# A change to a kernel

A Trainium2 kernel in raw Bass. Each change is traced through the code before it is run; then its result is given, and at the end why.

## The inputs

From the reference program:

~~~python
D_MODEL = 2048
BATCH = 1
SEQ = 256
DEPTH = 2
GRID_W = 64
CTX_LEN = 256
D_MIX = D_MODEL
D_CONV = D_MIX // 4
D_ATTN = D_MIX // 2
D_POOL = D_MIX // 4
N_HEADS = 8
V_DIM = D_ATTN // N_HEADS
QK_DIM = V_DIM // 2
ATTN_SCALE = QK_DIM ** -0.5
Q_BLOCK = 128
CONV_W = 3
POOL_WINDOWS = (2, 4, 8, 16)
N_POOL_GROUPS = 4
POOL_GROUP = D_POOL // N_POOL_GROUPS
ROPE_THETA = 10000.0
LN_EPS = 1e-5
RMS_EPS = 1e-5
DEEPNORM_ALPHA = (2 * DEPTH) ** 0.25
DEEPNORM_BETA = (8 * DEPTH) ** -0.25
SPLIT_SIZES = (D_CONV, D_CONV, D_CONV, D_CONV, D_ATTN, D_ATTN, D_ATTN, D_ATTN, D_POOL, D_POOL)
SPLIT_POINTS = tuple(int(s) for s in np.cumsum(SPLIT_SIZES)[:-1])
D_IN = sum(SPLIT_SIZES)
ATT_K_OFF = 4 * D_CONV + D_ATTN
ATT_V_END = 4 * D_CONV + 3 * D_ATTN
DEPTH_2 = 1
HEAD_DIM = 128
N_HEADS_MOBA = D_MODEL // (2 * HEAD_DIM)
N_HEADS_FOX = D_MODEL // (2 * HEAD_DIM)
MOBA_WIDTH = N_HEADS_MOBA * HEAD_DIM
FOX_WIDTH = N_HEADS_FOX * HEAD_DIM
MOBA_BLOCK = 256
MOBA_TOPK = 3
def setup_inputs(seed=0):
    out = dict(first_inputs(seed))
    for name, value in second_inputs(seed + 1).items():
        if name != "x":
            out[name + "_2"] = value
    return out
def setup_inputs(seed=0):
    import zlib
    import numpy as np
    out = dict(_drawn_inputs(seed))
    spreads = {}
    factors = {'ctx': 2.933,
     'b_mod': 5.718,
     'lam_q1': 8.0,
     'lam_k1': 8.0,
     'lam_q2': 8.0,
     'lam_k2': 8.0,
     'subln_g': 8.0,
     'pool_scale': 8.0,
     'norm_mix_g_2': 5.645,
     'norm_mlp_g_2': 3.241,
     'norm_final_g_2': 2.764}
    for name, (base, spread) in spreads.items():
        noise = np.random.default_rng([zlib.crc32(name.encode()), seed]).standard_normal(out[name].shape)
        drawn = base * np.exp(spread * noise) if base else spread * noise
        out[name] = __import__('jax').numpy.asarray(drawn.astype(out[name].dtype))
    for name, factor in factors.items():
        out[name] = (out[name] * factor).astype(out[name].dtype)
    return out
~~~

## The kernel

This version passes the check below. Parts that the changes do not touch are left out, as marked.

~~~python
import math
from contextlib import ExitStack
import numpy as np
import concourse.bass as bass
from concourse import mybir
F32 = mybir.dt.float32
F32R = mybir.dt.float32r
ALU = mybir.AluOpType
ACT = mybir.ActivationFunctionType
AX = mybir.AxisListType.X
P = 128
D = 2048
TOK = 256
WIDE = 2 * TOK
# ... lines 15 to 17 left out
QK = 64
# ... lines 19 to 22 left out
DIFF_SCALE = QK ** -0.5
# ... lines 24 to 29 left out
SQUARE = 32
# ... lines 31 to 81 left out
class InOrder:
    def __init__(self, engine, own):
        self.engine, self.own, self.base, self.count, self.last = engine, own, 0, 0, None
    def inc_own(self, instruction):
        instruction.then_inc(self.own, 1)
        self.count += 1
        self.last = (self.own, self.base + self.count)
    def inc(self, instruction, semaphore, value):
        instruction.then_inc(semaphore, 1)
        self.last = (semaphore, value)
    def wait_own(self):
        self.engine.wait_ge(*self.last)
    def enter_loop(self, i, steps):
        self.outer = (self.base, self.count, steps)
        self.base, self.count = self.base + self.count + i * steps, 0
        self.last = (self.own, self.base)
    def leave_loop(self, turns):
        base, count, steps = self.outer
        assert self.count == steps, f"the body takes {self.count} steps, not {steps}"
        self.base, self.count = base, count + turns * steps
        self.last = (self.own, self.base + self.count)
class Unit:
    def __init__(self, first, i=0, per=0, j=0):
# ... lines 105 to 109 left out
        place = weight_place(start)
# ... lines 111 to 113 left out
        self.bank = 0 if start < PAIRS else start % 2
# ... lines 115 to 121 left out
        return self
    def early(self, n):
        return self.fixed is not None and self.fixed < n
def two_blocks(nc, stream, tokens, cond, vectors, lam_in, pool_w, w_forget, rope, squares, tables, final_gain, out):
    ctx = ExitStack()
    with ctx:
        at = [16512]
        def place(name, shape, dtype=F32, offset=None):
            here = at[0] if offset is None else offset
            if offset is None:
                at[0] += -(-4 * int(np.prod(shape)) // 32) * 32
                assert at[0] <= nc.sbuf_usable_end, (name, at[0] - nc.sbuf_usable_end)
            return nc.alloc_sbuf_tensor_at(name, [P, *shape], dtype, offset=here)
        def sem(name):
            return ctx.enter_context(nc.semaphore(name))
        raw = place("raw", [RAW_SLOTS, UNIT])
        w_hi = place("w_hi", [SPLIT_SLOTS, HALF], F32R)
        w_lo = place("w_lo", [SPLIT_SLOTS, HALF], F32R)
        x_at = at[0]
        x = place("x", [KT, 2, WIDE], F32R)
        xs = place("xs", [KT, 2, TOK], F32R, x_at)
        gates = place("gates", [2 * KT, TOK], F32, x_at + 4 * KT * WIDE)
        out2_x = place("out2_x", [2, KT, TOK], F32R, x_at + 4 * KT * WIDE)
        mlp_x = place("mlp_x", [KT, 2, TOK], F32R, x_at)
        hidden = place("hidden", [KT, 2, TOK], F32R, x_at + 4 * KT * WIDE)
        res = place("res", [KT, WIDE])
        z = place("z", [2, WIDE])
# ... lines 149 to 161 stand in the diff
        se = place("se", [WIDE])
        shared_at = at[0]
        conv_in = place("conv_in", [2, TOK + 2])
        pad_a = place("pad_a", [2, TOK + 16])
        pad_b = place("pad_b", [2, TOK + 16])
        rope_sb = place("rope_sb", [2, TOK])
        shared_end = at[0]
        ident = place("ident", [P])
        mean_w = place("mean_w", [P])
        pool_sb = place("pool_sb", [P])
        vec = place("vec", [VEC_WIDTH])
        mod = place("mod", [LAYERS * NMOD, 2])
        cond_sb = place("cond_sb", [KT, 2])
        cond_e = place("cond_e", [KT, 2])
        cond_x = place("cond_x", [KT, SQUARE + 2 * (SHARE - 1)])
        chooser = place("chooser", [2 * SHARE])
        gate_ones = place("gate_ones", [SQUARE + 2 * (SHARE - 1)])
        tiny = place("tiny", [64])
        table_sb = place("table_sb", [5, TOK], F32, shared_at)
        wf_raw = place("wf_raw", [KT, HEADS], F32, shared_at + 5120)
        wf_hi = place("wf_hi", [KT, HEADS], F32R, shared_at + 5632)
        wf_lo = place("wf_lo", [KT, HEADS], F32R, shared_at + 6144)
        log_f = place("log_f", [2], F32, shared_at + 6656)
        cum_f = place("cum_f", [2], F32, shared_at + 6688)
        log_b = place("log_b", [2, P], F32, shared_at + 6848)
        assert shared_at + 6848 + 1024 <= shared_end
        def vcol(name, i):
# ... lines 189 to 248 left out
                return res[:, HEADS + h:HEADS + h + n, P * t:P * (t + 1)]
            return res[:, bass.ds(4 + 2 * h + t // 2, n, step=2), TOK + P * (t % 2):TOK + P * (t % 2 + 1)]
        def v2_rows(c, p, t):
            return res[:, HEADS * c + p, TOK + P * t:TOK + P * (t + 1)]
        banks = [ctx.enter_context(nc.psum_tensor(f"bank{n}", [P, WIDE], F32)) for n in range(8)]
        gemm_bank, att = banks[0:2], banks[2:8]
        v_banks = [[att[2:6], [*att[0:2], gemm_bank[1], att[2]]], [[*att[3:6], gemm_bank[1]], att[0:4]]]
        gate_acc = [work[:, 0, :], work[:, 1, :], a_t[:, 0, :], se[:, :]]
        mean_at = [att[1][:, :], att[2][:, 0:TOK]]
        stats_at = [att[2], att[4]]
        last_stats = rstd_at = att[0]
        v2_banks = [att[4:6], gemm_bank, [att[0], att[2]], att[4:6]]
        raw_full = [sem(f"raw_full{n}") for n in range(RAW_SLOTS)]
        hi_done = sem("hi_done")
        lo_done = sem("lo_done")
        mod_mm = sem("mod_mm")
        gate_used = sem("gate_used")
        gate_sum = sem("gate_sum")
        modz_full = sem("modz_full")
        mod_sum = sem("mod_sum")
        mod_done = sem("mod_done")
        half_used = sem("half_used")
        z_full = sem("z_full")
        z_used = sem("z_used")
        z_sum = sem("z_sum")
        se_full = sem("se_full")
        h_full = sem("h_full")
        h_odd = sem("h_odd")
# ... lines 277 to 283 stand in the diff
        exp_done = sem("exp_done")
        a_full = sem("a_full")
        t_done = sem("t_done")
        at_full = sem("at_full")
        v_out = sem("v_out")
        ot_used = sem("ot_used")
        o_done = sem("o_done")
        ss_full = sem("ss_full")
        rs_full = sem("rs_full")
        o_full = sem("o_full")
        ot_done = sem("ot_done")
        pool_d = sem("pool_d")
        pool_mm = sem("pool_mm")
        pool_w_in = sem("pool_w_in")
        xres_in = [sem(f"xres_in{n}") for n in range(2)]
        pivot_done = sem("pivot_done")
        sum_full = sem("sum_full")
        mu_done = sem("mu_done")
        var_full = sem("var_full")
        cen_done = sem("cen_done")
        csq_full = sem("csq_full")
        csq_used = sem("csq_used")
        sq_full = sem("sq_full")
        sq_used = sem("sq_used")
        lnx_done = sem("lnx_done")
        scaled = sem("scaled")
        mean_full = sem("mean_full")
        most_done = sem("most_done")
# ... lines 312 to 355 left out
        def qk_count(l, h, kind):
            return 2 * (HEADS * l + h) + int(kind == "k") + 1
# ... lines 358 to 360 left out
        def in_slots(l):
            found = []
            for p in range(HEADS // 2):
                for s, (kind, half) in enumerate(IN_SLOTS):
# ... lines 365 to 399 left out
        def _(pool):
            own = InOrder(pool, pool_own)
            own.inc_own(pool.memset(pad_a[:], 0.0))
            def windows(l, g):
# ... lines 404 to 411 left out
                for edge in (slice(0, 8), slice(TOK + 8, TOK + 16)):
# ... lines 413 to 435 left out
                own.inc(pool.tensor_tensor(row, dst[:, 0:n, 8:8 + TOK], row, ALU.subtract), pool_d, done + 1)
# ... lines 437 to 482 left out
        def _(act):
# ... lines 484 to 487 left out
            def round_half(unit, g):
# ... lines 489 to 492 left out
                own.inc(act.activation(w_hi[:, 2 * unit.parity + g, :],
                                          raw[:, unit.slot, g * HALF:(g + 1) * HALF], ACT.Copy),
                           hi_done, 2 * unit.number + g + 1)
            def take(unit, gain=None):
# ... lines 497 to 501 left out
                source = gemm_bank[unit.bank]
                if gain is None:
                    last = act.activation(z[:, unit.bank, :], source[:, :], ACT.Copy)
                else:
                    for s in range(2):
                        cols = slice(TOK * s, TOK * (s + 1))
                        last = act.activation(z[:, unit.bank, cols], source[:, cols], ACT.Copy,
# ... lines 509 to 513 left out
            def take_v(l, group, rows, used):
                act.wait_ge(half_used, used)
                for t in rows:
                    bank = v_banks[l][group][t]
                    if group == 0:
                        last = act.activation(v_heads(l, 0, 4, t), bank[:, :].rearrange("p (h d) -> p h d", h=4), ACT.Copy)
                    else:
                        for n in range(2):
                            last = act.activation(v_heads(l, 4 + 2 * n, 2, t),
                                                  bank[:, TOK * n:TOK * (n + 1)].rearrange("p (h d) -> p h d", h=2), ACT.Copy)
# ... lines 524 to 541 left out
            def slot(unit, gate=None, wide=True, after=None, last=False, gain=None, between=None, late=False, chain=None,
                     target=None):
# ... lines 544 to 550 left out
                if gate is not None:
                    if wide:
# ... lines 553 to 555 left out
                    t = WIDE if wide else TOK
                    own.inc(act.activation(se[:, 0:t] if target is None else target, z[:, unit.bank, 0:t], ACT.Tanh, scale=0.5),
# ... lines 558 to 562 left out
            def take_mod(turn, b, row):
                act.wait_ge(mod_mm, mods_before(turn + 1))
                t = 2 * P if turn < KT else WIDE
                own.inc(act.activation(z[:, row, 0:t], gemm_bank[b][:, 0:t], ACT.Copy), modz_full, turn + 1)
            def round_even(k):
# ... lines 568 to 570 left out
                for s in range(2):
                    cols = slice(TOK * s, TOK * (s + 1))
                    last = act.activation(h_tmp[0][:, cols], res[:, k, cols], ACT.Identity,
# ... lines 574 to 576 left out
                act.activation(x[:, k, 0, :], h_tmp[0], ACT.Copy).then_inc(xhi_done, 1)
            act.wait_ge(cond_in, 16)
            act.activation(cond_e[:], cond_sb[:], ACT.Exp, scale=-1.0).then_inc(cond_exp, 1)
            for k in range(KT):
# ... lines 581 to 588 left out
                else:
                    act.wait_ge(h_odd, k // 2 + 1)
                    act.activation(x[:, k, 0, :], h_tmp[1], ACT.Copy).then_inc(xhi_done, 1)
# ... lines 592 to 596 left out
            def softmax(count, t_list):
                for n, t in enumerate(t_list):
                    act.wait_ge(top_done, count + n + 1)
# ... lines 600 to 602 left out
                    own.inc(last, exp_done, count + n + 1)
            def scores(t, m):
                return att[2 * t + m][:, :] if t < 2 else att[4 + m][:, TOK * (t - 2):TOK * (t - 1)]
            def late_tile(k):
                act.activation(x_late[:, k, 0, :], res[:, LATE[k], TOK:WIDE], ACT.Copy).then_inc(xhi_done, 1)
# ... lines 608 to 616 left out
                late_tile(15)
            def layer_in(l):
                n_tiles = 4 if l == 0 else 2
                for unit, s, kind, p, half, wide in in_slots(l):
                    h = 2 * p + half
                    gate = {"ag": half, "cg": 2, "pg": 3}.get(kind)
                    if gate is not None:
                        gate = 16 * l + 4 * p + gate
                    early = l == 1 and kind in ("cg", "pg")
                    def chain():
                        if kind in ("cu", "cg"):
                            n = 3 if l == 0 else 2
                            head = 2 * p + int(kind == "cg")
                            for c in range(n):
                                act.wait_ge(t_done, t_banks(l, head) + c + 1)
                                own.inc(act.activation(a_t[:, c, :], att[c][:, :], ACT.Copy),
                                           at_full, t_banks(l, head) + c + 1)
                        elif s in (5, 10):
                            head = 2 * p + int(s == 10)
                            act.wait_ge(o_done, 8 * l + head + 1)
                            for t in range(n_tiles):
                                if t:
                                    own.wait_own()
                                squares = act.activation(junk, att[3][:, P * t:P * (t + 1)], ACT.Square,
                                                         accum_out=o_ss[:, t:t + 1])
                                if t < n_tiles - 1:
                                    own.inc_own(squares)
                            own.inc(squares, ss_full, 8 * l + head + 1)
# ... lines 645 to 653 stand in the diff
                            take_mod(KT + (unit.fixed - PAIRED) // 16, 1, 1)
                        if kind == "ag":
                            softmax(tiles(l, h), range(n_tiles))
                        elif not early:
                            chain()
                        if l == 0 and p == 3 and s in (8, 10):
                            y_tile(wide_tile(int(s == 10)), int(s == 10), slice(0, WIDE))
                        if l == 1 and p == 3 and 7 <= s <= 10:
                            if s == 7:
                                act.wait_ge(ot_used, 8 + 6)
                                act.wait_ge(z_used, unit.taken - 7)
                            for k in range(3 * s - 21, 3 * s - 18):
                                late_tile(k)
                    if l == 0 and (unit.fixed - PAIRED) % 16 == 15 and s != 3:
                        take_mod(KT + (unit.fixed - PAIRED) // 16, 1, 1)
                    def rest_of_operand():
                        if l == 1:
                            round_half(unit.ahead(2), 0)
                            last_tiles(unit)
                            return
                        act.wait_ge(lo_done, 2 * W_OUT0 + 1)
                        for k in range(WIDE_FIRST, KT):
                            if k == 13:
                                act.wait_ge(y_all, 1)
                            y_tile(wide_tile(k), k, slice(0, WIDE))
                        round_half(unit.ahead(2), 1)
                    slot(unit, gate=gate, wide=wide, after=after, chain=chain if early else None,
# ... lines 681 to 711 left out
            def norm(l, t):
                square(l, KT - 1, 1)
                if l == 0:
                    act.wait_ge(gate_sum, 1)
                    act.wait_ge(z_used, taken_before(W_IN1))
                    own.inc(act.activation(z[:, 1, :], gemm_bank[0][:, :], ACT.Copy), modz_full, TURNS + 1)
                for k in range(KT):
                    act.wait_ge(scaled, 16 * l + k + 1)
                    if l == 0:
# ... lines 721 to 723 left out
                        for s in range(2):
                            cols = slice(TOK * s, TOK * (s + 1))
                            last = act.activation(h[:, cols], res[:, k, cols], ACT.Identity,
# ... lines 727 to 729 left out
                        act.activation(x[:, k, 0, :], h, ACT.Copy).then_inc(xhi_done, 1)
# ... lines 731 to 734 left out
                    else:
# ... lines 736 to 738 left out
                        act.activation(xs[:, k, 0, :], r, ACT.Copy, scale=vcol("norm_mix_g", k)).then_inc(xhi_done, 1)
# ... lines 740 to 746 left out
            def y_tile(target, k, cols):
                act.activation(target[:, 0, 0:cols.stop - cols.start], res[:, k, cols], ACT.Copy).then_inc(xhi_done, 1)
# ... lines 749 to 757 left out
            act.activation(wf_hi[:], wf_raw[:], ACT.Copy).then_inc(f_hi, 1)
# ... lines 759 to 765 left out
            def take_v2(group):
                act.wait_ge(half_used, 2 * (W_IN2 + (7 if group < 2 else 4 * group + 3)) + 2)
                for t in range(2):
                    own.inc(act.activation(res[:, 4 * group:4 * group + 4, TOK + P * t:TOK + P * (t + 1)],
                                              v2_banks[group][t][:, :].rearrange("p (h d) -> p h d", h=4), ACT.Copy,
# ... lines 771 to 781 left out
            def softmax2(p, kind):
                count = TILES1 + 2 * p + kind
                act.wait_ge(top_done, count + 1)
                for t in range(2):
                    keys = P * (t + 1)
                    last = act.activation(work[:, 2 * kind + t, 0:keys], work[:, 2 * kind + t, 0:keys], ACT.Exp,
                                          bias=top_s[:, 2 * kind + t:2 * kind + t + 1], scale=HEAD_SCALE,
                                          accum_out=sums[:, 2 * kind + t:2 * kind + t + 1])
                own.inc(last, exp_done, count + 1)
            for p in range(HEADS):
                for s, kind in enumerate(IN2_SLOTS):
                    unit = Unit(W_IN2 + V_UNITS2 + SLOTS2 * p + s)
                    def after():
                        if kind in ("ga0", "gb0"):
                            c = int(kind == "gb0")
                            act.wait_ge(t_done, TBANKS1 + 2 * p + c + 1)
                            own.inc(act.activation(a_t[:, c, 0:3 * P], att[2][:, 0:3 * P], ACT.Copy),
# ... lines 799 to 802 left out
                        if p == HEADS - 1 and k is not None:
                            y_tile(proj_tile(k), k, slice(TOK, WIDE))
                    def rest_of_operand():
                        act.wait_ge(lo_done, 2 * W_PROJ)
                        for k in range(PROJ_FIRST, KT):
                            if k == KT - 1:
                                act.wait_ge(y_all, 2)
                            y_tile(proj_tile(k), k, slice(TOK, WIDE))
                        round_half(unit.ahead(2), 1)
                    gate = 32 + 4 * p + s - 4 if s >= 4 else None
                    target = gates[:, KT * int(kind[1] == "b") + 2 * p + s % 2, :] if s >= 4 else None
                    slot(unit, gate=gate, wide=False, after=after, target=target,
                         between=rest_of_operand if p == HEADS - 1 and kind == "gb1" else None)
            with act.Fori(0, 4) as i:
                own.enter_loop(i, 0)
                for j in range(4):
# ... lines 819 to 822 left out
                    act.activation(z_b[:, j % 2, :], att[j % 2][:, :], ACT.Copy, scale=0.5)
                    own.inc(act.activation(z[:, j % 2, :], gemm_bank[j % 2][:, :], ACT.Copy, scale=0.5),
# ... lines 825 to 827 left out
                    act.activation(out2_x[:, 0, 4 * i + j, :], res[:, 4 * i + j, TOK:WIDE], ACT.Copy).then_inc(xhi_done, 1)
                own.leave_loop(4)
            with act.Fori(0, 4) as i:
                own.enter_loop(i, 0)
                for j in range(4):
                    unit = Unit(W_OUT2, i, 4, j)
                    k = 4 * i + j
                    def after():
                        act.wait_ge(h_full, k + 1)
                        act.activation(mlp_x[:, k, 0, :], h_tmp[j % 2][:, 0:TOK], ACT.Copy).then_inc(xhi_done, 1)
# ... lines 838 to 841 left out
            def up(first, c):
                with act.Fori(0, 4) as i:
                    own.enter_loop(i, 0)
                    for j in range(4):
                        unit = Unit(first, i, 4, j).taken_as(taken_before(W_MLP) + 16 * c + 4 * i + j)
                        k = 4 * i + j
                        def after():
                            act.wait_ge(h_full, 16 + 16 * c + k + 1)
                            act.activation(hidden[:, k, 0, :], h_tmp[0][:, 0:TOK], ACT.Copy).then_inc(xhi_done, 1)
                            if c == 0 and j % 2:
                                m = 2 * i + j // 2
                                act.wait_ge(turned, m + 1)
                                act.activation(res[:, bass.ds(m, 2, step=8), TOK:WIDE], halves(att[4 + j // 2][:, :]), ACT.Copy)\
# ... lines 855 to 867 left out
            def scale_out(t, pieces, full):
                act.wait_ge(token_done, t + 1)
                for n in pieces:
                    act.activation(by_token(t, n), by_token(t, n), ACT.Copy, scale=token_rstd[:, t:t + 1])\
# ... lines 872 to 896 left out
        def _(dve):
# ... lines 898 to 914 left out
            def rest_half(unit, g):
                dve.wait_ge(hi_done, 2 * unit.number + g + 1)
                n = 2 * unit.parity + g
                own.inc(dve.tensor_tensor(w_lo[:, n, :], raw[:, unit.slot, g * HALF:(g + 1) * HALF],
                                             w_hi[:, n, :].bitcast(F32), ALU.subtract),
                           lo_done, 2 * unit.number + g + 1)
            def slot(unit, epilogue, before=None, after=None, last=False, between=None, late=False, tail=None, apart=False):
# ... lines 922 to 929 left out
                own.inc(epilogue(z[:, unit.bank, :]), z_used, unit.taken + 1)
# ... lines 931 to 975 left out
            def modulation(turn, b, places):
                dve.wait_ge(mod_sum, turn + 1)
                sums_at = gemm_bank[b][:, 0:8 * SHARE].rearrange("p (c g s) -> p g c s", c=4, s=2)
                for m, first, n, c, width in places:
                    for s in range(2):
                        target = mod[:, m:m + width * n, s].rearrange("p (g c) -> p g c", g=n)
                        bias = vec[:, VEC_COLS["b_mod"] + m:VEC_COLS["b_mod"] + m + width * n]
                        last = dve.tensor_tensor(target, sums_at[:, first:first + n, c:c + width, s],
                                                 bias.rearrange("p (g c) -> p g c", g=n), ALU.add)
                own.inc(last, mod_done, turn + 1)
            def rest_tile(n, k, source, target, t):
                dve.wait_ge(xhi_done, 16 * n + k + 1)
                own.inc(dve.tensor_tensor(target[:, 1, 0:t], source, target[:, 0, 0:t].bitcast(F32),
                                             ALU.subtract), x_full, 16 * n + k + 1)
            def rest_x(n, k, source, target, t):
                rest_tile(n, k, source, target[:, k], t)
# ... lines 992 to 1001 left out
            for k in range(KT):
# ... lines 1003 to 1005 left out
                if k % 2:
# ... lines 1007 to 1010 left out
                    for s in range(2):
                        cols = slice(TOK * s, TOK * (s + 1))
                        last = dve.tensor_scalar(h_tmp[1][:, cols], res[:, k, cols], mod[:, KT + k, s:s + 1],
# ... lines 1014 to 1031 left out
            for l in range(LAYERS):
                tt(tiny[:, 4 * l + 2:4 * l + 3], tiny[:, 4 * l + 1:4 * l + 2], tiny[:, 4 * l:4 * l + 1], ALU.subtract)
# ... lines 1034 to 1040 left out
            def layer_in(l):
                n_tiles = 4 if l == 0 else 2
                ycols = slice(0, WIDE) if l == 0 else slice(TOK, WIDE)
                t_y = ycols.stop - ycols.start
                nseq = t_y // TOK
                def seq(ap):
                    return ap.rearrange("p (n t) -> p n t", t=TOK)
                for unit, s, kind, p, half, wide in in_slots(l):
                    h = 2 * p + half
                    gate = {"ag": half, "cg": 2, "pg": 3}.get(kind)
                    if gate is not None:
                        gate = 16 * l + 4 * p + gate
                    def twice_silu(zz):
                        dve.wait_ge(se_full, gate + 1)
                        stt(se[:, 0:t_y], se[:, 0:t_y], 1.0, zz, ALU.add, ALU.mult)
                    def scale_output():
                        hh = 8 * l + 2 * p + int(s == 10)
                        dve.wait_ge(rs_full, hh + 1)
                        for t in range(n_tiles):
                            last = dve.tensor_scalar(o_sb[:, P * t:P * (t + 1)], att[3][:, P * t:P * (t + 1)],
                                                     o_rs[:, t:t + 1], None, ALU.mult)
                        own.inc(last, o_full, hh + 1)
                    def epilogue(zz):
                        if not wide:
                            ins = dve.tensor_tensor(zz[:, 0:TOK], zz[:, 0:TOK], zz[:, TOK:WIDE], ALU.add)
                            if gate is None:
                                own.inc_own(ins)
                            else:
                                own.inc(ins, z_sum, gate - 16 + 1)
# ... lines 1070 to 1089 stand in the diff
                        if kind == "cu":
                            return dve.tensor_copy(res[:, 4 * p + 2, ycols], zt)
                        y = res[:, 4 * p + 2, ycols]
                        if kind == "cc":
                            tt(conv_in[:, 0:nseq, 1:TOK + 1], seq(zt), seq(y), ALU.mult)
                            own.wait_own()
                            w = [vcol("conv_w", 12 * l + 4 * c + p) for c in range(3)]
                            ts(seq(y), conv_in[:, 0:nseq, 0:TOK], w[0], ALU.mult)
                            own.wait_own()
                            stt(seq(y), conv_in[:, 0:nseq, 1:TOK + 1], w[1], seq(y), ALU.mult, ALU.add)
                            own.wait_own()
                            return stt_i(seq(y), conv_in[:, 0:nseq, 2:TOK + 2], w[2], seq(y), ALU.mult, ALU.add)
                        if kind == "cb":
                            return dve.tensor_tensor(y, y, zt, ALU.mult)
                        if kind == "cg":
                            twice_silu(zt)
                            own.wait_own()
                            return stt_i(y, se[:, 0:t_y], 0.5, y, ALU.mult, ALU.mult)
                        y = res[:, 4 * p + 3, ycols]
                        if kind == "pu":
                            return dve.tensor_copy(y, zt)
                        if l == 1:
                            scale_output()
                        twice_silu(zt)
                        dve.wait_ge(pool_mm, 4 * l + p + 1)
                        own.wait_own()
                        return stt_i(y, att[5][:, 0:t_y], vcol("pool_scale", 4 * l + p), se[:, 0:t_y],
                                     ALU.mult, ALU.mult)
                    def before():
                        if s in (3, 8):
                            h = 2 * p + int(s == 8)
                            for t in range(n_tiles):
# ... lines 1122 to 1129 left out
                    def after():
                        if kind == "ag":
                            for group in ((0,), (1,), (2, 3))[:n_tiles - 1 if l == 0 else 2]:
                                dve.wait_ge(s_done, tiles(l, h) + group[-1] + 1)
# ... lines 1134 to 1174 left out
            def residual(l, k, b, loaded):
                def epilogue(zz):
                    if l == 0:
                        dve.wait_ge(xres_in[b], 16 * loaded)
                        return stt_i(res[:, k, :], x_res[b], ALPHA, zz, ALU.mult, ALU.add)
                    tt(zz[:, 0:TOK], zz[:, 0:TOK], zz[:, TOK:WIDE], ALU.add)
                    own.wait_own()
                    r = res[:, k, 0:TOK]
                    return stt_i(r, zz[:, 0:TOK], mod[:, NMOD + 2 * KT + k, 0:1], r, ALU.mult, ALU.add)
# ... lines 1184 to 1227 left out
            def add(k):
                def epilogue(zz):
                    tt(zz[:, 0:TOK], zz[:, 0:TOK], zz[:, TOK:WIDE], ALU.add)
                    own.wait_own()
                    r = res[:, k, 0:TOK]
                    return dve.tensor_tensor(r, r, zz[:, 0:TOK], ALU.add)
                return epilogue
            def finish_rsqrt(t, eps, n, variance=att[1], target=rstd):
# ... lines 1236 to 1242 left out
                tt(target[:, 0:t], rstd[:, 0:t], newton[:, 0:t], ALU.mult)
                own.wait_own()
            def norm(l, t):
# ... lines 1246 to 1256 left out
                own.inc(stt_i(norm_var[:, 0:n], square_cols, LN_EPS, norm_var[:, 0:n], ALU.add, ALU.subtract), var_full, l + 1)
                own.inc(dve.memset(tiny[:, 62:63], 0.0), csq_used, 16 * l + KT)
                def minus(k):
                    tt(res[:, k, 0:t], res[:, k, 0:t], mean, ALU.subtract)
                def rest(k):
# ... lines 1262 to 1265 left out
                    own.inc(stt_i(xs[:, k, 1, :], res[:, k, 0:TOK], vcol("norm_mix_g", k),
                                  xs[:, k, 0, :].bitcast(F32), ALU.mult, ALU.subtract), x_full, 16 * 4 + k + 1)
# ... lines 1268 to 1325 left out
            own.inc(dve.tensor_tensor(wf_lo[:], wf_raw[:], wf_hi[:].bitcast(F32), ALU.subtract), f_lo, 1)
            norm(1, TOK)
            finish_rsqrt(TOK, RMS_EPS, 2, target=rms_mix)
# ... lines 1329 to 1346 left out
            own.inc(dve.tensor_tensor(log_rows, log_rows, gate_rows, ALU.subtract), f_full, 1)
# ... lines 1348 to 1357 left out
            for p in range(HEADS):
                for s, kind in enumerate(IN2_SLOTS):
# ... lines 1360 to 1362 left out
                    def epilogue(zz):
                        zt = zz[:, 0:TOK]
                        cols = slice(TOK * c, TOK * (c + 1))
                        tt(zt, zt, zz[:, TOK:WIDE], ALU.add)
                        own.wait_own()
                        if kind[0] in "qk":
                            target = q_t if kind[0] == "q" else k_t
                            return dve.tensor_tensor(target[:, cols], zt, rms_mix, ALU.mult)
# ... lines 1371 to 1396 left out
                    def after():
                        if kind in ("qb", "ga0"):
                            c = int(kind == "ga0")
                            count = TILES1 + 2 * p + c
                            dve.wait_ge(s_done, count + 1)
                            dve.wait_ge(o_done, HEADS1 + 2 * p)
                            for t in range(2):
                                keys = P * (t + 1)
                                w = work[:, 2 * c + t, 0:keys]
                                sc = att[c][:, TOK * t:TOK * t + keys]
                                if c == 0:
                                    stt(w, table_sb[:, t, 0:keys], vcol("slope", p), sc, ALU.mult, ALU.add)
                                else:
                                    stt(w, sc, cum_f[:, t:t + 1], table_sb[:, 2 + t, 0:keys], ALU.add, ALU.add)
# ... lines 1411 to 1415 left out
                            own.inc(dve.tensor_scalar(top_s[:, 2 * c:2 * c + 2], top[:, 2 * c:2 * c + 2],
                                                         -HEAD_SCALE, None, ALU.mult), top_done, count + 1)
# ... lines 1418 to 1432 left out
            with dve.Fori(0, 4) as i:
                own.enter_loop(i, STEPS["proj"])
                for j in range(4):
                    unit = Unit(W_PROJ, i, 4, j)
                    k = 4 * i + j
                    def epilogue(zz):
                        zb = z_b[:, j % 2, :]
                        tt(zz[:, 0:TOK], zz[:, 0:TOK], zz[:, TOK:WIDE], ALU.add)
                        tt(zb[:, 0:TOK], zb[:, 0:TOK], zb[:, TOK:WIDE], ALU.add)
                        own.wait_own()
                        stt(zz[:, 0:TOK], gates[:, k, :], 1.0, zz[:, 0:TOK], ALU.add, ALU.mult)
                        stt(zb[:, 0:TOK], gates[:, KT + k, :], 1.0, zb[:, 0:TOK], ALU.add, ALU.mult)
                        own.wait_own()
                        return dve.tensor_tensor(res[:, k, TOK:WIDE], zz[:, 0:TOK], zb[:, 0:TOK], ALU.add)
# ... lines 1447 to 1486 left out
            for c in range(4):
                def up(unit, k):
                    def epilogue(zz):
                        tt(zz[:, 0:TOK], zz[:, 0:TOK], zz[:, TOK:WIDE], ALU.add)
                        own.wait_own()
                        stt(h_tmp[0][:, 0:TOK], zz[:, 0:TOK], 0.0, zz[:, 0:TOK], ALU.max, ALU.mult)
# ... lines 1493 to 1564 left out
        def _(pe):
            def product(unit, mode, phase, operand, halfway=None):
                bank = gemm_bank[unit.bank]
                tile = operand if callable(operand) else lambda k: operand[:, k]
                for g in range(2):
# ... lines 1570 to 1584 left out
                    if mode == "wide":
                        for kk in range(KT // 2):
# ... lines 1587 to 1591 left out
                            pe.matmul(bank[:, :], hi, tile(k)[:, 0, :], start=k == 0, stop=False)
                            pe.matmul(bank[:, :], hi, tile(k)[:, 1, :], start=False, stop=False)
                            ins = pe.matmul(bank[:, :], lo, tile(k)[:, 0, :], start=False, stop=k == KT - 1)
                    else:
                        apart = mode == "pair"
                        b = att[unit.bank] if apart and g == 1 else bank
# ... lines 1598 to 1607 left out
            def value_half(unit, g, begin, to, phase, operand, ready=None, also=None, rows_of=None):
                pe.wait_ge(lo_done, 2 * unit.number + g + 1)
                n = 2 * unit.parity + g
                for kk in range(2):
# ... lines 1612 to 1614 left out
                    if k == 0 and phase and ready is None:
                        pe.wait_ge(xhi_done, 16 * phase + 1)
                        for t, bank in enumerate(to):
                            rows = slice(P * t, P * (t + 1))
                            pe.matmul(bank[:, :], operand[:, k, 0, rows], hi, start=True, stop=False)
                            pe.matmul(bank[:, :], operand[:, k, 0, rows], lo, start=False, stop=False)
                        pe.wait_ge(x_full, 16 * phase + 1)
                        for t, bank in enumerate(to):
                            pe.matmul(bank[:, :], operand[:, k, 1, P * t:P * (t + 1)], hi, start=False, stop=False)
# ... lines 1624 to 1629 left out
                    for t, bank in enumerate(to):
# ... lines 1631 to 1634 left out
                        rows = slice(P * t, P * (t + 1))
                        pe.matmul(bank[:, :], operand[:, k, 0, rows], hi, start=k == 0, stop=False)
                        pe.matmul(bank[:, :], operand[:, k, 0, rows], lo, start=False, stop=False)
                        ins = pe.matmul(bank[:, :], operand[:, k, 1, rows], hi, start=False, stop=k == KT - 1)
                ins.then_inc(half_used, 1)
            def mod_product(u, b):
                place, q = mod_place(u), u % 4
                turn, group, first, end = mod_rows(u)
                window = slice(2 * (SHARE - 1 - group), 2 * (SHARE - 1 - group) + SQUARE)
                pe.wait_ge(raw_full[place % RAW_SLOTS], 16 * (place // RAW_SLOTS + 1))
                for j in range(4):
                    rows = slice(SQUARE * j, SQUARE * (j + 1))
                    ins = pe.matmul(gemm_bank[b][rows, :], cond_x[:, 4 * q + j, window],
                                    raw[:, place % RAW_SLOTS, WIDE * j:WIDE * (j + 1)], start=u == first, stop=u == end)
                ins.then_inc(mod_mm, 1)
            def mod_early(u):
                place, side = mod_place(u), u % 2
                pe.wait_ge(raw_full[place % RAW_SLOTS], 16 * (place // RAW_SLOTS + 1))
                for n in range(KT):
                    rows = slice(SQUARE * (n % 4), SQUARE * (n % 4 + 1))
                    ins = pe.matmul(gemm_bank[0][rows, P * side:P * (side + 1)],
# ... lines 1656 to 1676 left out
            def stay_awake(bank, count):
                for n in range(count):
                    pe.matmul(bank[0:SQUARE, 0:TOK], cond_x[:, 0, 0:SQUARE], cond_rows[:, 0:TOK], start=True, stop=True)
            cond_rows = cond_x.rearrange("p k f -> p (k f)")
            def value_tile(k, group, rows_of):
# ... lines 1682 to 1686 left out
                for t in rows_of:
                    bank, rows = v_banks[0][group][t], slice(P * t, P * (t + 1))
                    pe.matmul(bank[:, :], x[:, k, 0, rows], hi, start=k == 0, stop=False)
                    pe.matmul(bank[:, :], x[:, k, 0, rows], lo, start=False, stop=False)
                    ins = pe.matmul(bank[:, :], x[:, k, 1, rows], hi, start=False, stop=k == KT - 1)
# ... lines 1692 to 1719 left out
                        for g in range(2):
                            value_half(Unit(8 + kq), g, 4 * kq + 2 * g, v_banks[0][1], 0, x, rows_of=range(3, 4))
                    return
                for kq in range(4):
                    for g in range(2):
                        value_half(Unit(first + kq), g, 4 * kq + 2 * g, v_banks[1][0], 2, x)
                def ready(t):
                    if t >= 2:
                        pe.wait_ge(v_out, 8 * l + t - 1)
                for kq in range(4):
                    unit = Unit(first + 4 + kq)
                    for g in range(2):
                        value_half(unit, g, 4 * kq + 2 * g, v_banks[l][1], 2 * l, x, ready)
            def turn_output(l, h):
                pe.wait_ge(o_full, 8 * l + h + 1)
                for t in range(4 if l == 0 else 2):
                    ins = pe.transpose(att[4][:, P * t:P * (t + 1)], o_sb[:, P * t:P * (t + 1)], ident[:])
                ins.then_inc(ot_done, 1)
            def layer_in(l):
                n_tiles = 4 if l == 0 else 2
                ycols = slice(0, WIDE) if l == 0 else slice(TOK, WIDE)
                values(l)
                for unit, s, kind, p, half, wide in in_slots(l):
                    halfway = mod_beside(unit.fixed) if l == 0 else None
                    product(unit, "wide" if wide else "narrow", 2 * l, x, halfway)
                    if kind == "ag":
                        h = 2 * p + half
# ... lines 1747 to 1760 stand in the diff
                        for t in range(2):
                            pe.wait_ge(a_full, tiles(l, h) + t + 1)
                            for c in range(4):
                                ins = pe.transpose(att[t][:, P * c:P * (c + 1)], probs(t, 0)[:, P * c:P * (c + 1)],
                                                   ident[:])
                            ins.then_inc(t_done, 1)
                        if l == 0:
                            pe.wait_ge(a_full, tiles(l, h) + 4)
                            for t in range(2, 4):
                                for c in range(2):
                                    n = 2 * (t - 2) + c
                                    ins = pe.transpose(att[2][:, P * n:P * (n + 1)], probs(t, 0)[:, P * c:P * (c + 1)],
                                                       ident[:])
                            ins.then_inc(t_done, 1)
                        if s == 9:
                            pe.wait_ge(pool_w_in, 64 * l + 16 * p + 16)
                            pe.wait_ge(pool_d, 4 * l + p + 1)
                            pe.wait_ge(exp_done, tiles(l, h) + n_tiles)
                            pe.matmul(att[5][:, 0:ycols.stop - ycols.start], pool_sb[:, :],
                                      res[:, 4 * p + 3, ycols], start=True, stop=True).then_inc(pool_mm, 1)
                    elif s in (5, 10):
                        h = 2 * p + int(s == 10)
                        pe.wait_ge(at_full, t_banks(l, h) + (3 if l == 0 else 2))
                        for t in range(n_tiles):
                            o = att[3][:, P * t:P * (t + 1)]
                            n_keys = 4 if t < 2 else 2
                            for c in range(n_keys):
# ... lines 1788 to 1803 left out
            def means(l, t):
                pe.wait_ge(sum_full, l + 1)
                n = t // P
                def columns(bank, w, source):
                    for b in range(n):
                        ins = pe.matmul(bank[:, w * n + b:w * n + b + 1], source[:, P * b:P * (b + 1)], mean_w[:, 0:1],
# ... lines 1810 to 1821 left out
                if l == 0:
                    pe.wait_ge(gate_used, KT)
                    pe.wait_ge(z_full, Unit(W_OUT0 + 14).taken + 1)
                    for g in range(SHARE):
                        window = slice(2 * (SHARE - 1 - g), 2 * (SHARE - 1 - g) + SQUARE)
# ... lines 1827 to 1841 left out
            for k in range(KT):
                unit = Unit(W_OUT0 + k)
                product(unit, "wide", 1, wide_tile)
# ... lines 1845 to 1876 left out
            for p in range(HEADS):
                for s, kind in enumerate(IN2_SLOTS):
# ... lines 1879 to 1895 left out
                    if kind in ("ga0", "gb0"):
                        c = int(kind == "gb0")
                        pe.wait_ge(a_full, TILES1 + 2 * p + c + 1)
                        for n, (t, kb) in enumerate(((0, 0), (1, 0), (1, 1))):
# ... lines 1900 to 1902 left out
                    if kind in ("qb", "ga0"):
# ... lines 1904 to 1907 left out
                        for t in range(2):
                            keys = P * (t + 1)
                            o = att[c][:, TOK * t:TOK * t + keys]
                            q = q_t[:, TOK * c + P * t:TOK * c + P * (t + 1)]
                            ins = pe.matmul(o, q, k_t[:, TOK * c:TOK * c + keys], start=True, stop=c == 0)
                            if c == 1:
                                ins = pe.matmul(o, log_b[:, 0, :], table_sb[:, 4, 0:keys], start=False, stop=t == 0)
# ... lines 1915 to 1917 left out
                        ins.then_inc(s_done, 1)
# ... lines 1919 to 1941 left out
            def by_tokens(c, unit, q, b, tokens=range(2)):
                for g in range(2):
                    pe.wait_ge(lo_done, 2 * unit.number + g + 1)
                    n = 2 * (unit.parity) + g
                    for kk in range(2):
# ... lines 1947 to 1950 left out
                        for t in tokens:
                            bank = att[2 + 2 * b + t]
                            h_hi = hidden[:, k, 0, P * t:P * (t + 1)]
                            pe.matmul(bank[:, :], h_hi, hi, start=k == 0, stop=False)
                            pe.matmul(bank[:, :], h_hi, lo, start=False, stop=False)
                            ins = pe.matmul(bank[:, :], hidden[:, k, 1, P * t:P * (t + 1)], hi, start=False, stop=k == KT - 1)
# ... lines 1957 to 2041 left out
def shape_tables():
    n = QK // 4
# ... lines 2044 to 2061 left out
    for g, w in enumerate(WINDOWS):
# ... lines 2063 to 2099 left out
~~~

## The check

Each version is built for the chip and then run in the instruction-level simulator with its race detector on. The run must end, and the outputs must be finite and agree with the reference within bounds. A version can fail by a data race, a semaphore race, a deadlock, NaN or inf, wrong values, a read of memory that it has not written, or a refusal by the build. The simulator fills memory that was never written with NaN and refuses most reads of bytes that still belong to an earlier tile.

## Change 1, to the kernel above

~~~diff
--- before.py
+++ after.py
@@ -149,13 +149,14 @@
         q_at = at[0]
         q_t = place("q_t", [WIDE])
         k_t = place("k_t", [WIDE])
-        qk_hi = place("qk_hi", [2, WIDE], F32R, q_at)
+        q_x = place("q_x", [2, TOK], F32R, q_at)
+        context_q, context_k = (place(f"context_{n}", [TOK], F32, q_at + 8 * TOK + 4 * TOK * i) for i, n in enumerate("qk"))
         v_last = place("v_last", [2, WIDE])
         gain_sb = place("gain_sb", [D], F32, q_at)
         wide_first = place("wide_first", [2, 2, WIDE], F32R, q_at)
         work_at = at[0]
         work = place("work", [6, WIDE])
-        qk_lo = place("qk_lo", [2, WIDE], F32R, work_at + 16 * WIDE)
+        k_x = place("k_x", [2, WIDE], F32R, work_at + 16 * WIDE)
         proj_first = [place(f"proj_first{n}", [2, 2, TOK], F32R, here)
                       for n, here in enumerate((q_at + 4 * D // 2, work_at + 16 * WIDE, q_at))]
         a_t = place("a_t", [3, WIDE])
@@ -277,7 +278,7 @@
         xhi_done = sem("xhi_done")
         x_full = sem("x_full")
         y_all = sem("y_all")
-        turned_pairs = sem("turned_pairs")
+        qk_ready = sem("qk_ready")
         qk_rounded = sem("qk_rounded")
         s_done = sem("s_done")
         top_done = sem("top_done")
@@ -645,9 +646,11 @@
                     def after():
                         if kind in ("q", "k"):
                             count = qk_count(l, h, kind)
-                            t = WIDE if wide else TOK
-                            act.wait_ge(turned_pairs, count)
-                            own.inc(act.activation(qk_hi[:, int(kind == "k"), 0:t], z[:, unit.bank, 0:t], ACT.Copy),
+                            rounded = q_x[:, 0, :] if kind == "q" else k_x[:, 0, :]
+                            if l == 0:
+                                act.activation((context_q if kind == "q" else context_k)[:], z[:, unit.bank, TOK:WIDE], ACT.Copy)
+                            act.wait_ge(qk_ready, count)
+                            own.inc(act.activation(rounded, z[:, unit.bank, 0:TOK if kind == "q" else WIDE], ACT.Copy),
                                        qk_rounded, count)
                         if l == 0 and kind == "ag" and (unit.fixed - PAIRED) % 16 == 14:
                             act.wait_ge(z_used, unit.taken + 1)
@@ -1070,20 +1073,18 @@
                             own.wait_own()
                         zt = zz[:, 0:t_y]
                         if kind in ("q", "k"):
-                            count, part = qk_count(l, h, kind), int(kind == "k")
-                            t = WIDE if wide else TOK
+                            count = qk_count(l, h, kind)
+                            target, cols = (q_x, slice(0, TOK)) if kind == "q" else (k_x, slice(0, WIDE))
                             own.inc_own(dve.stream_shuffle(se[:, 0:TOK], zz[:, 0:TOK],
                                                         [(n + 16) % 32 for n in range(32)]))
                             own.wait_own()
                             tt(zz[:, 0:TOK], zz[:, 0:TOK], rope_sb[:, 0, :], ALU.mult)
                             tt(se[:, 0:TOK], se[:, 0:TOK], rope_sb[:, 1, :], ALU.mult)
                             own.wait_own()
-                            own.inc(dve.tensor_tensor(zz[:, 0:TOK], zz[:, 0:TOK], se[:, 0:TOK], ALU.add),
-                                       turned_pairs, count)
+                            own.inc(dve.tensor_tensor(zz[:, 0:TOK], zz[:, 0:TOK], se[:, 0:TOK], ALU.add), qk_ready, count)
                             own.wait_own()
                             dve.wait_ge(qk_rounded, count)
-                            return dve.tensor_tensor(qk_lo[:, part, 0:t], zz[:, 0:t], qk_hi[:, part, 0:t].bitcast(F32),
-                                                     ALU.subtract)
+                            return dve.tensor_tensor(target[:, 1, :], zz[:, cols], target[:, 0, :].bitcast(F32), ALU.subtract)
                         if kind == "ag":
                             dve.wait_ge(se_full, gate + 1)
                             return stt_i(res[:, 4 * p + half, ycols], se[:, 0:t_y], 1.0, zt, ALU.add, ALU.mult)
@@ -1747,14 +1748,19 @@
                         pe.wait_ge(z_used, unit.taken)
                         pe.wait_ge(v_out, 8 * l + 8)
                         pe.wait_ge(ot_used, 8 * l + h)
-                        for t in range(n_tiles):
-                            keys = slice(0, WIDE) if t < 2 else slice(TOK, WIDE)
-                            for n, (a, b) in enumerate(((qk_hi, qk_hi), (qk_hi, qk_lo), (qk_lo, qk_hi))):
-                                for m in range(2):
-                                    rows = slice(QK * m, QK * (m + 1))
-                                    o = att[2 * t + m][:, :] if t < 2 else att[4 + m][:, TOK * (t - 2):TOK * (t - 1)]
-                                    ins = pe.matmul(o, a[rows, 0, P * t:P * (t + 1)], b[rows, 1, keys],
+                        maps = [slice(0, QK), slice(QK, P)]
+                        for t in range(2):
+                            mine = slice(P * t, P * (t + 1))
+                            for n, (a, b) in enumerate(((0, 0), (0, 1), (1, 0))):
+                                for m, rows in enumerate(maps):
+                                    ins = pe.matmul(att[2 * t + m][:, :], q_x[rows, a, mine], k_x[rows, b, :],
                                                     start=n == 0, stop=n == 2)
+                            ins.then_inc(s_done, 1)
+                        for t in range(2, n_tiles):
+                            mine = slice(P * (t - 2), P * (t - 1))
+                            for m, rows in enumerate(maps):
+                                ins = pe.matmul(att[4 + m][:, TOK * (t - 2):TOK * (t - 1)], context_q[rows, mine],
+                                                context_k[rows, :], start=True, stop=True)
                             ins.then_inc(s_done, 1)
                     elif s in (4, 9):
                         h = 2 * p + int(s == 9)
~~~

### Trace

1. The hunks, in diff order.
 - Buffers at `q_at`: `qk_hi` [2, 512] F32R is replaced by `q_x` [2, 256] F32R plus F32 `context_q` and `context_k`, [256] each.
 - Buffers at `work_at + 16 * WIDE`: `qk_lo` is replaced by `k_x` [2, 512] F32R.
 - Semaphore: `turned_pairs` becomes `qk_ready`.
 - ACT `after()` for q and k: a context copy out of `z[:, unit.bank, TOK:WIDE]` is added in layer 0, and the rounding copy goes to `q_x` (256 columns) or `k_x` (512).
 - DVE epilogue: the remainder goes to `target[:, 1, :]`, and the increment goes to `qk_ready`.
 - PE scores: t = 0, 1 use three F32R products in att[0..3]; t = 2, 3 use one F32 product each in att[4], att[5].

2. Bytes at `q_at`. `q_t` and `k_t` take 2048 each, so 4096 in all. `q_x` covers 0 to 2047. `context_q` starts at 8 * 256 = 2048 and has 1024 bytes. `context_k` starts at 3072 and ends at 4096, where `v_last` begins. All of these have explicit offsets, so `at[0]` does not move. `k_x` starts at byte 8192 of `work` and has 4096 bytes, so it is exactly work rows 4 and 5, as `qk_lo` was. There is no overlap and no growth.

3. Who writes each new operand? `q_x[:, 0]` and `k_x[:, 0]` come from ACT, the `[:, 1]` halves from DVE after `dve.wait_ge(qk_rounded, count)`. `context_q` and `context_k` come from ACT under `if l == 0`. They are read only in `range(2, n_tiles)`, which is empty for layer 1 (n_tiles = 2). Key columns 0 to 511 are all read for t < 2 in both layers, and the rounding copy writes all 512. In layer 1 that needs a wide k unit; the earlier scores also read 512 keys there. No unwritten byte is found.

4. Values. Tokens 0 to 255 are rotated, 256 to 511 are context. For t = 2, `mine` is 0:128 of `context_q`, which is z columns 256:384, the old `P * t` slice. For t = 3 it is 128:256, which is columns 384:512. Keys are z 256:512, the old `slice(TOK, WIDE)`. One F32 product replaces the three split products. Output columns are 0:256 for t = 2 and 256:512 for t = 3, again as before. The second start clears the bank's bits, but the Trainium skill's PSUM page says only bits are cleared, and t = 2 accumulates nothing further. Values agree.

5. Operand legality. Each matmul pairs F32R with F32R or F32 with F32. The rows are 0:64 and 64:128, at most 512 output columns, in one bank. The two row tiles m = 0 and 1 write different banks (att[2t] and att[2t+1], or att[4] and att[5]). This closes.

6. Semaphore counts. `qk_count(0, 0, "q")` is 1, k is 2; the next head has 3 and 4; the last head of layer 1 (l = 1, h = 7) has 31 and 32. DVE increments `qk_ready` once per unit, then waits for `qk_rounded`; ACT waits for `qk_ready`, then increments `qk_rounded`. The added copy waits on nothing, so no cycle appears. `s_done` rises four times per head in layer 0 and twice in layer 1, as before.

7. Does PE see the context copies complete? The copy has no increment of its own, but the rounding copy behind it on ACT's queue carries `qk_rounded`. The kernel already lets a later ACT increment stand for earlier ones (`take` increments only `last`), and the Trainium skill's TensorE page calls ACT strict FIFO. DVE waits for `qk_rounded` before the instruction that raises `z_used`, and PE has `pe.wait_ge(z_used, unit.taken)` before the scores. The chain for the k unit covers both copies.

8. Can the copy overwrite `context_q` while PE still reads the previous head's? ACT ran `softmax` for that head, waiting for `top_done` of all four tiles, which DVE raises after `s_done`. That closes the overwrite. `k_x[:, 0]` in work row 4 is written behind `qk_ready` for k. In the old form DVE wrote row 4 already at the q unit, which precedes this point, so its prior readers were done earlier. This closes too. The `wide_first` tiles over `q_at` are written after `softmax` in slots 8 and 10, so the last scores have been read.

9. What orders the new copy's own input? The line is `act.activation((context_q if kind == "q" else context_k)[:], z[:, unit.bank, TOK:WIDE], ACT.Copy)`. The writer of those bytes is `take`, on the same engine: `last = act.activation(z[:, unit.bank, :], source[:, :], ACT.Copy)`. For the first q unit this is a 512-column write of z, followed by a read of its columns 256 to 511, its tail.
 In the old code the only z read in this branch stood behind `act.wait_ge(turned_pairs, count)`. DVE raised that after its epilogue had consumed z, so ACT learned that its own write was complete. The new copy stands in front of `act.wait_ge(qk_ready, count)`, so that wait cannot cover it.

10. Is FIFO order enough? The Trainium skill's VectorE page reports that a same-engine read-after-write without a semaphore reads stale data on DVE, and that a ScalarE accumulator output used by the next op is stale as well. So strict FIFO issue is no proof that data is visible. The kernel treats ACT so too: between two Square activations that both write `junk`, it places `own.wait_own()` when t > 0.

11. Could an omitted line of `slot` supply the wait? The printed part shows that a gated slot has a block under `if wide:` before its Tanh reads z. That is the place for a wait on ACT's own take, and it is inside `if gate is not None:`. For kinds q and k, gate is None, since the dictionary holds only ag, cg and pg, so that block is skipped. The lines before it (544 to 550) and lines 558 to 562 are left out. A `round_half` among them would wait for weight data or weight-buffer use, and units two ahead give no news of this z write. No printed line orders the pair.

12. The other half of z: DVE rewrites columns 0:256 during rotation, while the new copy reads 256:512. They are disjoint. The next `take` into that z bank comes after `z_used`, which follows `qk_rounded`, so the overwrite side closes.

13. Weighing. Layout, counts, shapes, values and PE's view of the copies close. What stays open is the context copy reading z behind ACT's own take, at the first q unit of layer 0 and at all sixteen q and k units of that layer. A race detector that demands completion between dependent instructions on one engine meets this before any output is compared. The forecast is a data race on `z` in ACT; the residual chance lies in the omitted lines of `slot`.

Verdict before the run: it fails with a data race (chance of passing: 27 in 100).

### Result

The version failed with a data race.

~~~text
RaceCondition: Single-core race (core 0)
READ(z_59) without proper synchronization with prior op WRITE(z_59) which is Activation instruction #96, but this READ is only synchronized with Activation instructions through #90.
Prior Instruction I-1017 : ACT Activation wait:S[half_used]>=26 out=[dt.float32@z_59_set:[[1024, 128], [1, 512]]] in=[dt.float32@bank0_set:[[512, 128], [1, 512]], 0, 1, 0] func=ActivationFunctionType.Copy  update:S[z_full]++1
Current Instruction I-1020 : ACT Activation out=[dt.float32@context_q_63_set:[[256, 128], [1, 256]]] in=[dt.float32@z_59_set+256:[[1024, 128], [1, 256]], 0, 1, 0] func=ActivationFunctionType.Copy 
~~~

## Trying a fix

Step 9 of the trace found this. I-1017 is the `take` that writes all 512 columns of `z` and raises `z_full`; I-1020 is the `context_q` copy of columns 256 to 511. ACT's knowledge of its own work ends at #90, short of #96. The copy has to stand behind `act.wait_ge(qk_ready, count)`.

~~~diff
--- before.py
+++ after.py
@@ -648,7 +648,7 @@
                             count = qk_count(l, h, kind)
                             rounded = q_x[:, 0, :] if kind == "q" else k_x[:, 0, :]
+                            act.wait_ge(qk_ready, count)
                             if l == 0:
                                 act.activation((context_q if kind == "q" else context_k)[:], z[:, unit.bank, TOK:WIDE], ACT.Copy)
-                            act.wait_ge(qk_ready, count)
                             own.inc(act.activation(rounded, z[:, unit.bank, 0:TOK if kind == "q" else WIDE], ACT.Copy),
                                        qk_rounded, count)
~~~

DVE raises `qk_ready` only after it has consumed this unit of `z`, so the wait tells ACT that its `take` is complete; the kernel before the change read all 512 columns behind the same kind of wait. The copy still precedes the increment of `qk_rounded`, so PE sees it. No count or byte changes and no wait is added, so no cycle appears. The remaining risk is a second race on reused bytes such as `k_x` in `work`. Chance of passing: 87 in 100.

The patched version passed the check.

The run confirms that the wait ahead of the copy closes the race and leaves no second fault that the check sees; the patched version was not run on a chip. It cures the fault and gives up the context copy's overlap with the rotation.

"only after it has consumed this unit of `z`" is wrong: only columns 0 to 255 are consumed by then. That DVE has waited for `z_full` rests on a left-out line.

## Why change 1 failed

Queue order on ACT does not count as completion for the race detector; the message supplies this rule. In the kernel before the change, both halves of z were read behind `act.wait_ge(turned_pairs, count)`, which protected the read of columns 256 to 511 as well.

Harm on a chip is not run and not settled. The page cited in step 10 measures stale same-engine reads for DVE tails and for a ScalarE accumulator used as the next `scale`; the pair here is an ACT tensor read after an ACT write. On DVE one intervening op removes the effect, and the printed code does not show whether ACT runs an instruction between the take and the copy.

The trace in hindsight. The forecast of a data race was right. Step 9 decided it, by noting that the new copy stands in front of the `qk_ready` wait and reads what `take` wrote; steps 10 and 11 kept FIFO order and the gated block from closing it. The byte total in step 2, the counts in step 6 and the sixteen units in step 13 hold on recount.

Step 9 says that DVE had consumed z before the old increment; the printed epilogue had by then consumed only columns 0 to 255. What matters is the wait for the whole take, likely in a left-out line.

Step 11 guessed the use of the omitted block in `slot`, step 12 took the `z_used` wait from left-out lines of `take`, and step 8 relied on the unprinted `wide_tile`. The failing run settles step 11's doubt: nothing omitted orders this pair. The pass of the patched version bears out the overwrite orders of steps 8 and 12 in the simulator only with the copy behind the `qk_ready` wait; for the copy in its first place no run shows them.

To carry over. When a change adds a read, on ACT or DVE, of bytes that the same engine has written, check that a wait or an explicit drain proving the write complete stands before the new read, not merely before the next older read.
